# A change to a kernel

A Trainium2 kernel in raw Bass. Each change is traced through the code before it is run; then its result is given, and at the end why.

## The inputs

From the reference program:

~~~python
D_MODEL = 1024
BATCH = 1
SEQ = 1024
DEPTH = 1
DEC_BATCH = 8
DEC_SEQ = 4
PAST_LEN = 1024
PAGE_SIZE = 128
HEAD_DIM = 64
NSA_HEADS = 8
NSA_GROUPS = 2
NSA_HPG = NSA_HEADS // NSA_GROUPS
RET_HEADS = 4
RET_DK = 64
RET_DV = 64
MEM_HEADS = 4
N_MEM = 256
CMP_BLK = 32
CMP_STRIDE = 16
CMP_HID = 256
SLC_BLK = 64
N_SEL = 16
WINDOW = 512
Q_BLK = 128
RET_CHUNK = 128
N_EXPERTS = 32
TOP_K = 4
D_FF = 1024
SWIGLU_LIMIT = 7.0
SWIGLU_ALPHA = 1.702
MOE_BLK = 128
EPS = 1e-6
NEG = -1e30
BIG = 1e9
ROPE_BASE = 10000.0
SLC_RATIO = SLC_BLK // CMP_STRIDE
CMP_OVL = CMP_BLK // CMP_STRIDE - 1
NSA_Q_COLS = NSA_HEADS * HEAD_DIM
NSA_KV_COLS = 2 * NSA_GROUPS * HEAD_DIM
NSA_GATE_COLS = 3 * NSA_HEADS
RET_QK_COLS = RET_HEADS * RET_DK
RET_V_COLS = RET_HEADS * RET_DV
MEM_Q_COLS = MEM_HEADS * HEAD_DIM
SPLIT_SIZES = (NSA_Q_COLS, NSA_KV_COLS, NSA_KV_COLS, NSA_KV_COLS, NSA_GATE_COLS,
               RET_QK_COLS, RET_QK_COLS, RET_V_COLS, RET_V_COLS, MEM_Q_COLS)
~~~

The reference program's inputs, by name, type and shape:

~~~text
x_prompt: float32 [1, 1024, 1024]
x_sample: float32 [8, 4, 1024]
mem_prompt: float32 [1, 256, 1024]
cache_cmp_kv: float32 [1, 80, 128, 2, 2, 64]
cache_slc_kv: float32 [1, 80, 128, 2, 2, 64]
cache_win_kv: float32 [1, 8, 512, 2, 2, 64]
state_ret: float32 [1, 8, 4, 64, 64]
cache_mem_kv: float32 [1, 8, 256, 2, 4, 64]
page_table: int32 [8, 8]
norm1_g: float32 [1, 1024]
w_in: float32 [1, 1024, 2584]
q_norm_g: float32 [1, 64]
k_norm_cmp_g: float32 [1, 64]
k_norm_slc_g: float32 [1, 64]
k_norm_win_g: float32 [1, 64]
cmp_pe_k: float32 [1, 32, 64]
cmp_w1_k: float32 [1, 2048, 256]
cmp_w2_k: float32 [1, 256, 64]
cmp_pe_v: float32 [1, 32, 64]
cmp_w1_v: float32 [1, 2048, 256]
cmp_w2_v: float32 [1, 256, 64]
ret_norm_g: float32 [1, 64]
mem_norm_g: float32 [1, 1024]
w_mem_kv: float32 [1, 1024, 512]
mem_q_norm_g: float32 [1, 64]
mem_k_norm_g: float32 [1, 64]
w_out: float32 [1, 1024, 1024]
norm2_g: float32 [1, 1024]
w_router: float32 [1, 1024, 32]
b_router: float32 [1, 32]
w_up: float32 [1, 32, 1024, 2048]
b_up: float32 [1, 32, 2048]
w_down: float32 [1, 32, 1024, 1024]
b_down: float32 [1, 32, 1024]
~~~

## The kernel

This version passes the check below. Parts that the changes do not touch are left out, as marked.

~~~python
import concourse.bass as bass
from concourse import mybir
from contextlib import ExitStack
ALU = mybir.AluOpType
ACT = mybir.ActivationFunctionType
AX = mybir.AxisListType
F32 = mybir.dt.float32
BF16 = mybir.dt.bfloat16
I32 = mybir.dt.int32
P = 128
D = 1024
KC = D // P
S = 1024
PT = S // P
DB, QS = 8, 4
SR = DB * QS
T = S + SR
NT = PT + 1
HD = 64
G, HPG = 2, 4
# ... lines 21 to 26 left out
NCMP = 63
# ... lines 28 to 32 left out
NE, TOPK, FF = 32, 4, 1024
# ... lines 34 to 40 left out
NG = -(-CAP // 32)
# ... lines 42 to 44 left out
PAD = 32 * NG
TROWS = -(-(T + PAD) // 256) * 256
def shape_tables():
# ... lines 48 to 87 left out
    ds = np.zeros((P, 4, SR))
# ... lines 89 to 112 left out
    at, packed = {}, []
# ... lines 114 to 153 left out
def phase_project(nc, k):
    i, o, at, C = k.i, k.o, k.at, k.C
    NA = NT + MT
    REST = (IN - 2048) // 4
# ... lines 158 to 161 left out
    with ExitStack() as ctx:
# ... lines 163 to 285 left out
        def _(pool):
            for t in range(NA):
                R, zz = rows(t), z[t % 2]
                pool.wait_ge(s_zev, zs(t + 1))
                if t < NT:
# ... lines 291 to 295 left out
                    nc.gpsimd.tensor_copy(k.gate[:R, t, :], zz[:R, CGT:CGT + 24]).then_inc(s_pool, 1)
# ... lines 297 to 306 left out
        def _(pe):
# ... lines 308 to 418 left out
            def keep_clock(n, out=None):
                for _ in range(n):
                    nc.tensor.matmul(sTp[:, 0, :] if out is None else out, ident, ident, start=True, stop=True)
# ... lines 422 to 435 left out
        def _(act):
# ... lines 437 to 444 left out
            def evict_z(t):
# ... lines 446 to 450 left out
                for n, (c0, cn) in enumerate(slices(t)):
# ... lines 452 to 461 left out
                    nc.scalar.copy(zz[:R, c0:c0 + cn], zp[s % 2][:R, :cn]).then_inc(s_zev, 1)
# ... lines 463 to 469 left out
            def evict_sample():
# ... lines 471 to 477 left out
                for n in range(4):
                    nc.scalar.copy(zz[:SR, 512 * n:512 * n + 512], zp[0][32 * n:32 * n + 32, :]).then_inc(s_zev, 1)
                evict_post(t - 1, 2)
                act.wait_ge(s_zmm, zs(t) + 6)
                for n in range(4):
                    c0 = 2048 + REST * n
                    ins = nc.scalar.copy(zz[:SR, c0:c0 + REST], zp[1][32 * n:32 * n + 32, :REST])
                ins.then_inc(s_zev, 2)
# ... lines 486 to 502 left out
            def evict_post(t, step):
# ... lines 504 to 506 left out
                if step == 2:
                    act.wait_ge(s_pt, g + 1)
                    if t >= NT:
                        nc.scalar.copy(k.mkT[:, :, (t - NT) * P:(t - NT + 1) * P], pt[g % 2][:, 0:2, :]).then_inc(s_ptev, 1)
# ... lines 511 to 514 left out
                    nc.scalar.copy(k.ksT[:, tk], q[:, 0, :R])
                    nc.scalar.copy(k.kwT[:, tk], q[:, 1, :R])
                    nc.scalar.activation(k.mqT[:, :, tk], q[:, 2:4, :R], ACT.Copy, scale=gq[:, 1:2]).then_inc(s_ptev, 1)
                if step == 3 and t < NT:
                    act.wait_ge(s_pt, g + 3)
                    nc.scalar.copy(k.rT[:, 0:4, :R], pt[g % 2][:, :, :R]).then_inc(s_ptev, 1)
                    act.wait_ge(s_pt, g + 4)
                    nc.scalar.copy(k.rT[:, 4:6, :R], pt[(g + 1) % 2][:, 0:2, :R]).then_inc(s_ptev, 1)
# ... lines 523 to 536 left out
        def _(dve):
            n_dc = [0]
            def link(ins):
                n_dc[0] += 1
                ins.then_inc(s_dc, 1)
                dve.wait_ge(s_dc, n_dc[0])
# ... lines 543 to 603 left out
            def retention_mask(t):
                dve.wait_ge(s_sT, t + 1)
                own = lambda ap, a: ap.rearrange("p (i a) n -> p a i n", a=2)[:, a]
                for a in range(2):
                    ins = nc.vector.tensor_tensor(own(sTm, a), (sTp, xT[1])[a][:, 0:2, :],
                                                  own(C[:, at["dmaskT"]].rearrange("p (h n) -> p h n", h=4), a), ALU.mult)
                ins.then_inc(s_sTm, 1)
            def retention_out(t):
                dve.wait_ge(s_o, t + 1)
                nc.vector.tensor_copy(k.oret[:, t, :], oR[:, 0:256])
                for pair in range(2):
                    for a in range(2):
                        own = slice(64 * a, 64 * a + 64)
                        state = Rbd[pair][own, own]
                        ins = nc.vector.scalar_tensor_tensor(out=state, in0=state, scalar=C[own, at["decay"]][:, pair:pair + 1],
                                                             in1=oR[own, 256 + 64 * pair:320 + 64 * pair], op0=ALU.mult, op1=ALU.add)
                ins.then_inc(s_R, 1)
# ... lines 621 to 648 left out
def phase_compress(nc, k):
    i, o, at, C, B = k.i, k.o, k.at, k.C, k.B
# ... lines 651 to 654 left out
    with ExitStack() as ctx:
# ... lines 656 to 662 left out
        after = [at_free(2048 * kv, 2048).rearrange("p (s q r x) -> p s q r x", s=2, q=16, r=8) for kv in range(2)]
# ... lines 664 to 702 left out
        s_bp, s_rc, s_tb, s_gn = sem("pe_bias_parts_copied"), sem("s_ret_out_copied"), sem("sample_tables_loaded"), sem("ret_gain_loaded")
# ... lines 704 to 719 left out
        def _(sp):
# ... lines 721 to 725 left out
            sp.dma_start(gain[:], i["ret_norm_g"].broadcast_to([P, HD])).then_inc(s_gn, 16)
# ... lines 727 to 745 left out
        def _(act):
            act.dma_start(k.value_w[0], wv[:, 0:12:2]).then_inc(s_w[1], 16)
            for op, gi, kv, *half in SEQ:
                nb = SRC[gi][1]
                if op == "T":
                    act.wait_ge(s_t, 2 * kv + 2)
                    nc.scalar.copy(by_phase(xT[kv][:, 1, :]), in_order(tp[(2 * kv + 1) % 3])).then_inc(s_te[1], 1)
                if (op, gi, kv) == ("T", 0, 1):
                    for done, value in k.z_stored:
                        act.wait_ge(done, value)
                    for R, ts in ((P, slice(0, PT)), (SR, slice(PT, NT))):
                        nc.scalar.activation(silu[:R, ts], k.rg[:R, ts], ACT.Sigmoid).then_inc(s_sg, 1)
                    load_pages(k, act, 1, BOTH, range(4), ACT_PAGES, s_xa[1])
                if op == "M":
# ... lines 760 to 766 left out
                    else:
# ... lines 768 to 770 left out
                        nc.scalar.copy(middle[n % 2][:], mid[n % 2]).then_inc(s_mc, 1)
# ... lines 772 to 924 left out
        def _(dve):
            n_dc = [0]
            def link(ins):
                n_dc[0] += 1
                ins.then_inc(s_dc, 1)
                dve.wait_ge(s_dc, n_dc[0])
            parts = ((P, slice(0, PT), 0, 4 * PT), (SR, slice(PT, NT), 4 * PT, 4 * NT))
# ... lines 932 to 947 left out
            def turned(kv):
# ... lines 949 to 1005 left out
            def gates():
                dve.wait_ge(s_sg, 2)
                dve.wait_ge(s_gn, 16)
# ... lines 1009 to 1021 left out
            for op, gi, kv, *half in SEQ:
# ... lines 1023 to 1028 left out
                if op == "T":
                    turned(kv)
# ... lines 1031 to 1066 left out
def phase_prompt(nc, k):
    i, o, at, C, B = k.i, k.o, k.at, k.C, k.B
# ... lines 1069 to 1103 left out
    with ExitStack() as ctx:
# ... lines 1105 to 1121 left out
        s_sc, s_nm, s_ex, s_p = sem("scores_done"), sem("neg_max_ready"), sem("exp_done"), sem("p_scaled")
# ... lines 1123 to 1132 left out
        def _(sp):
            for h in range(4):
                own = slice(64 * (h % 2), 64 * (h % 2) + 64)
# ... lines 1136 to 1147 left out
            sp.wait_ge(s_sc, ex_by[-1])
# ... lines 1149 to 1156 left out
        def _(pe):
            ident = C[:, at["ident"]]
            def scores(x):
                kind, qt, c = UNITS[x]
                q = slice(qt * P, qt * P + P)
# ... lines 1162 to 1176 left out
                else:
# ... lines 1178 to 1189 left out
                    else:
# ... lines 1191 to 1195 left out
                        for gg in range(G):
# ... lines 1197 to 1199 left out
                            if gg == 0:
                                mm.then_inc(s_sc, 1)
                mm.then_inc(s_sc, 1)
# ... lines 1203 to 1276 left out
        def _(act):
            def exponentials(x):
# ... lines 1279 to 1286 left out
                if kind == "M":
                    if qt:
                        act.wait_ge(s_t, last_step[("M", qt - 1, 0)] + 1)
                    for h in range(4):
                        c0 = 512 * (h % 2) + 256 * (h // 2)
                        ins = nc.scalar.activation(Pm[:, h, :], t[:, c0:c0 + 256], ACT.Exp, bias=nm[:, r, h:h + 1],
                                                   accum_out=den[:, r, h:h + 1])
                    ins.then_inc(s_ex, 1)
# ... lines 1295 to 1299 left out
                for g in range(G):
# ... lines 1301 to 1303 left out
                    ins = nc.scalar.activation(pbuf(qt, c)[:, g, b:b + w], src, ACT.Exp, bias=nm[:, r, g:g + 1],
                                               accum_out=den[:, r, g:g + 1])
                    if wide(x) or g:
                        ins.then_inc(s_ex, 1)
            def evict(y):
# ... lines 1309 to 1315 left out
                nc.scalar.copy(PTs[y % NPT][:w, 0:n], ptp[y % 2][:w, 0:n]).then_inc(s_te, 1)
            for t in range(NT):
                act.wait_ge(s_rt, t + 1)
                src = op[t % 2][:, 0:2 * P].rearrange("p (m x) -> p m x", m=2)[:, :, :rows(t)]
                nc.scalar.copy(k.mixT[:, 4:6, t * P:t * P + rows(t)], src).then_inc(s_re, 1)
            nc.scalar.activation(k.gate[:, 0:PT, :], k.gate[:, 0:PT, :], ACT.Sigmoid).then_inc(s_sg, 1)
            nc.scalar.activation(k.gate[:SR, PT, :], k.gate[:SR, PT, :], ACT.Sigmoid).then_inc(s_sg, 1)
# ... lines 1323 to 1330 left out
        def _(dve):
            n_dc = [0]
            def link(ins):
                n_dc[0] += 1
                ins.then_inc(s_dc, 1)
                dve.wait_ge(s_dc, n_dc[0])
            def maxima(x):
                kind, qt, c = UNITS[x]
                t, r = sc[x % 2], x % 4
                dve.wait_ge(s_sc, ex_by[x] - wide(x))
# ... lines 1341 to 1343 left out
                if kind == "C":
# ... lines 1345 to 1348 left out
                    ins = nc.vector.tensor_tensor(Pc[:], s3, bc(cst[:, 0, :], NCMP), ALU.add)
                elif kind == "M":
                    ins = red(nm[:, r, :].rearrange("p (i a) -> p a i", a=2), t[:].rearrange("p (a i n) -> p a i n", a=2, i=2))
                elif not wide(x):
                    ins = red(nm[:, r, 0:2], t[:].rearrange("p (g n) -> p g n", g=G)[:, :, 0:width(kind, qt)])
                else:
                    red(nm[:, r, 0:1], sc[0][:, 0:width(kind, qt)]).then_inc(s_nm, 1)
                    dve.wait_ge(s_sc, ex_by[x])
                    ins = red(nm[:, r, 1:2], sc[1][:, 0:width(kind, qt)])
                ins.then_inc(s_nm, 1)
            def scale(x):
# ... lines 1360 to 1362 left out
                if kind == "C":
                    link(nc.vector.tensor_reduce(cst[:, 1, :], Pc[:], AX.X, ALU.add))
                    link(nc.vector.reciprocal(cst[:, 1, :], cst[:, 1, :]))
                    branch = k.gate[:, qt, :].rearrange("p (g c x) -> p c g x", g=G, x=3)[:, :, :, 0]
# ... lines 1367 to 1370 left out
                    ins = nc.vector.tensor_tensor(Pc[:], Pc[:], bc(cst[:, 2, :], NCMP), ALU.mult)
                elif kind == "M":
                    link(nc.vector.reciprocal(rs[:, r, :], den[:, r, :]))
                    ins = nc.vector.tensor_tensor(Pm[:], Pm[:], bc(rs[:, r, :], 256), ALU.mult)
                else:
                    link(nc.vector.reciprocal(rs[:, r, 0:G], den[:, r, 0:G]))
                    w, b = width(kind, qt), base(kind)
                    for g in range(G):
                        p = pbuf(qt, c)[:, g, b:b + w]
                        gt = (g * HPG + c) * 3 + (1 if kind == "L" else 2)
                        ins = nc.vector.tensor_scalar(p, p, rs[:, r, g:g + 1], k.gate[:, qt, gt:gt + 1], ALU.mult, ALU.mult)
                ins.then_inc(s_p, 1)
            def output(n):
                qt = n // 2
                q = slice(qt * P, qt * P + P)
# ... lines 1386 to 1391 left out
            def spread_queries():
                dve.wait_ge(s_qz, 1)
                for st in range(2):
                    for g in range(G):
                        h = slice(64 * g, 64 * g + 64)
# ... lines 1397 to 1399 left out
                for a in range(2):
                    h = slice(64 * a, 64 * a + 64)
# ... lines 1402 to 1432 left out
def load_caches(eng, k, pool):
    for b in range(DB // 2):
        for pg in range(PAGES):
# ... lines 1436 to 1439 left out
            src = k.i["cache_slc_kv"][0, bass.ds(page, 1)].rearrange("o t k g d -> (o t) (k g d)")
# ... lines 1441 to 1448 left out
def load_w_out(eng, k, half, mix_loaded):
    wv = k.i["w_out"][0]
    c0 = slice(half * 512, half * 512 + 512)
# ... lines 1452 to 1455 left out
def phase_sample(nc, k):
    i, o, at, C, B = k.i, k.o, k.at, k.C, k.B
# ... lines 1458 to 1462 left out
    with ExitStack() as ctx:
# ... lines 1464 to 1491 left out
        def load_half(eng, c0, pages, loaded):
            for b in range(NB):
                for pg in pages:
                    n = (NB + b) * PAGES + pg
                    page = eng.value_load(k.pages[0:1, n:n + 1], min_val=0, max_val=i["cache_slc_kv"].shape[1] - 1)
                    src = i["cache_slc_kv"][0, bass.ds(page, 1)].rearrange("o t k g d -> (o t) (k g d)")
# ... lines 1498 to 1527 left out
        def _(pe):
# ... lines 1529 to 1569 left out
            def new_rows(st):
# ... lines 1571 to 1575 left out
                nc.tensor.matmul(sN[:, 128:152], B[:SR, at["rowsel"]][:, st * P:st * P + P], k.gate[:SR, PT, :],
# ... lines 1577 to 1687 left out
        def evict_keys(eng, copy, ch, e):
            for u in range(4):
# ... lines 1690 to 1695 left out
                copy(kT[:, ch % 2, u, :], tp[n % 3][:].rearrange("p a b -> p (a b)")).then_inc(s_te[e], 1)
        @block.scalar
        def _(act):
# ... lines 1699 to 1705 left out
            def turned_p(st):
                act.wait_ge(s_pt, 6 * st + 3)
                nc.scalar.copy(PTs[:, 0, :], tp[1][:].rearrange("p a b -> p (a b)")).then_inc(s_pe[1], 1)
            load_memory(act, k, (6, 7))
            exponential(Pr[:, CM:], sN[:, 64:64 + NCMP], nm[:, 0, 0:1], den[:, 0, 0:1], 1)
            for ch in range(5):
                evict_keys(act, nc.scalar.copy, ch, 1)
# ... lines 1713 to 1722 left out
            for ch in range(5, 8):
                evict_keys(act, nc.scalar.copy, ch, 1)
# ... lines 1725 to 1728 left out
        def _(dve):
            n_dc = [0]
            def link(ins):
                n_dc[0] += 1
                ins.then_inc(s_dc, 1)
                dve.wait_ge(s_dc, n_dc[0])
# ... lines 1735 to 1799 left out
            def mix(st):
                dve.wait_ge(s_ot, 1 if st == 0 else 3)
                for g in range(G):
                    h = slice(64 * g, 64 * g + 64)
# ... lines 1804 to 1835 left out
            for a in range(2):
                h = slice(64 * a, 64 * a + 64)
# ... lines 1838 to 1853 left out
def phase_moe(nc, k):
    i, at, C, B = k.i, k.at, k.C, k.B
    with ExitStack() as ctx:
# ... lines 1857 to 1876 left out
        hot, M = sb("onehot", [P, 2, TOPK, NE]), sb("chosen", [P, NT, NE])
        v8, i8, f8 = sb("top8", [P, 8]), sb("top8_at", [P, 8], mybir.dt.uint32), sb("top4_at", [P, TOPK])
        gd, gs = sb("gate_exp", [P, 2, TOPK]), sb("gate_sum", [P, 2])
        pair = sb("token_gate", [P, PT, TOPK, 2])
        slot, hd = sb("slot", [P, NE]), sb("slot_hot", [P, TOPK, NE])
        dest, pair_s, dest_s = sb("dest", [P, PT, TOPK], I32), sb("token_gate_s", [P, 2]), sb("dest_s", [P, 1], I32)
# ... lines 1883 to 1885 left out
        slots0 = sb("first_slots", [P, 4])
        U = [nat.rearrange("p (h c n) -> p h c n", h=2, c=KC), k.early[:]]
        Dn = mix[:, 0:8 * D].rearrange("p (q c n) -> p q c n", q=2, c=4)
        got, turned = sb("slot_rows", [P, 2, 32, 2]), sb("slot_columns", [P, 2, 2, 32])
        idx, gate = sb("row_index", [P, 8 * NE], I32), k.rT[:].rearrange("p a b -> p (a b)")[:, 0:8 * NE]
        idx_n, gate_n, bu_n = sb("row_index_cur", [P, 4, 8], I32), sb("gates_cur", [P, 2, 8]), sb("b_up_cur", [P, 4, 16])
# ... lines 1892 to 1896 left out
        hT, yT = (old[:, n * KC * PAD:(n + 1) * KC * PAD].rearrange("p (c n) -> p c n", c=KC) for n in range(2))
# ... lines 1898 to 1902 left out
        ones_e, nb, inc, st, over, cap = (row(n) for n in range(6))
# ... lines 1904 to 1909 left out
        up = [op[0][j].rearrange("p (h n) -> p h n", h=2) for j in range(2)]
        dn = [op[1][j] for j in range(2)]
        spread = tp[0][:].rearrange("p a b -> p (a b)")
# ... lines 1913 to 1919 left out
        s_m, s_rk, s_e, s_ge, s_d, s_sc = (sem("chosen_ready"), sem("ranks_done"), sem("gate_diff"), sem("gate_exp_done"),
# ... lines 1921 to 1923 left out
        s_pc, s_fi, s_ri, s_pd = sem("partial_counts"), sem("first_expert_ready"), sem("gate_sum_inverted"), sem("sample_gates_ready")
        s_ct, s_pl, s_or = sem("rows_counted"), sem("places_ready"), sem("order_spread")
        s_b, s_bt, s_bc, s_n = sem("bias_loaded"), sem("bias_transposed"), sem("bias_ready"), sem("order_ready")
        s_u = [sem(f"up_piece_loaded{q}") for q in range(2)]
        s_wd = [sem(f"down_piece_loaded{q}") for q in range(2)]
        s_i0, s_hs = sem("first_slots_loaded"), sem("sample_h_stored")
        s_il, s_io, s_is, s_ix = sem("slots_loaded"), sem("block_slots_loaded"), sem("slots_spread"), sem("row_index_ready")
        s_tu, s_rp, s_gc, s_gn = sem("slots_turned"), sem("slots_replicated"), sem("gate_columns_ready"), sem("gates_cur_ready")
        s_z, s_ov = sem("buffers_zeroed"), sem("overflow_listed")
        s_xg, s_hT = [sem(f"rows_gathered{a}") for a in range(NG)], sem("rowsT_ready")
        s_bu, s_up, s_gl, s_ln, s_sg, s_gm, s_a = (sem("b_up_ready"), sem("up_done"), sem("glu_ready"), sem("lin_ready"),
# ... lines 1935 to 1947 left out
        s_ls, s_li, s_lg, s_le = sem("last_slots_loaded"), sem("last_rows_listed"), sem("last_rows_summed_loaded"), sem("last_rows_stored")
# ... lines 1949 to 1957 left out
        slots = k.slot_dram.rearrange("e r w -> (e r) w")
# ... lines 1959 to 1974 left out
        groups = lambda n: sum(groups_of[:n]) if isinstance(n, int) else 4 * n + (sum(groups_of) - 4 * NE)
        added = lambda n: sum(groups_of[:min(n, LAST)]) if isinstance(n, int) else 4 * n + (sum(groups_of[:LAST]) - 4 * NE)
        gathers = lambda a, n: sum(g > a for g in groups_of[:n]) if isinstance(n, int) else n + (sum(g > a for g in groups_of) - NE)
        block = ctx.enter_context(nc.Block())
        def need(eng, semaphore, value, absorb=False):
            if isinstance(value, int) and value <= 0:
                return
            eng.wait_ge(semaphore, value)
            if absorb and not isinstance(value, int):
# ... lines 1984 to 1995 left out
        def ordered_expert(eng, n):
            at_place = first[0:1, 0:1] if n == 0 else k.order[0:1, PLACES[n]:PLACES[n] + 1]
            return eng.value_load(at_place, min_val=0, max_val=NE - 1)
        def overflow_expert(eng, b):
            return eng.value_load(obe[0:1, bass.ds(b, 1)], min_val=0, max_val=NE - 1)
        def load_first_slots(eng, e, quads):
            src = k.slot_dram[bass.ds(e, 1), 0:P, 0:1].rearrange("o (a j) w -> (o j) a w", j=32)
            with nc.allow_non_contiguous_dma(reason="one list, small"):
                for q in quads:
                    eng.dma_start(slots0[32 * q:32 * q + 32, :].unsqueeze(2), src).then_inc(s_i0, 16)
        def load_slots(eng, h):
            eng.dma_start(got[:, h], k.slot_dram[16 * h:16 * h + 16, 0:256, :].rearrange("e (a i) w -> e a (i w)", i=32)).then_inc(s_il, 16)
        @block.sync
        def _(sp):
            wu = i["w_up"][0].rearrange("e (k p) (h q n) -> e p k h q n", p=P, h=2, q=2)
            wd = i["w_down"][0].rearrange("e (q k p) n -> e p q k n", p=P, q=2)
            pick = lambda ap, e: ap[bass.ds(e, 1)].rearrange("o p k n -> (o p) k n")
# ... lines 2013 to 2021 left out
            def load_up(e, q):
                for h in range(2):
                    sp.dma_start(U[q][:, h], pick(wu[:, :, :, h, q, :], e)).then_inc(s_u[q], 16)
# ... lines 2025 to 2036 left out
            for t in range(PT):
                if t + 2 < NT:
                    load_x(t + 2)
                if t == PT - 1:
                    sp.wait_ge(s_fi, 1)
                    e0 = ordered_expert(sp, 0)
                    load_up(e0, 0)
                sp.wait_ge(s_h, t + 1)
                sp.dma_start(k.acc_dram[t * P:t * P + P, :], x2[t % 2]).then_inc(s_st[t % 2], 16)
                sp.dma_start(k.h_dram[t * P:t * P + P, :], h[t % 2][:]).then_inc(s_st[t % 2], 16)
# ... lines 2047 to 2055 stand in the diff
                sp.wait_ge(s_xg[a], 16)
            load_up(e0, 1)
            for a in range(2, groups_of[0]):
                sp.wait_ge(s_xg[a], 16)
# ... lines 2060 to 2065 stand in the diff
                e = ordered_expert(sp, n)
                for q in range(2):
                    sp.wait_ge(s_up, 8 * n + 4 * q - 4)
                    load_up(e, q)
                sp.wait_ge(s_dn, 8 * n)
                load_down(e)
            def body(b):
                start = sp.value_load(obs[0:1, bass.ds(b, 1)], min_val=0, max_val=NE * TROWS - OB)
                need(sp, s_ix, b + NE, absorb=True)
                sp.dma_start(got_o[0:4], slots[bass.ds(start, OB), :].rearrange("(a i) w -> a i w", i=32)).then_inc(s_io, 16)
                e = overflow_expert(sp, b)
                for q in range(2):
                    need(sp, s_up, 8 * (b + NE) + 4 * q - 4)
# ... lines 2079 to 2088 left out
            sp.wait_ge(s_up, 8 * LAST + 4)
# ... lines 2090 to 2099 left out
        def _(pool):
            at_rows = lambda ap: bass.IndirectOffsetOnAxis(ap=ap, axis=0)
            def gather(n, index, ng):
                need(pool, s_hT, groups(n), absorb=True)
                for a in range(ng):
                    nc.gpsimd.indirect_dma_start(out=xg[:, a, :], out_offset=None, in_=h_quarters, in_offset=at_rows(index(a))).then_inc(s_xg[a], 16)
            def add_rows(n, index, ng):
                need(pool, s_acc, added(n) * 16, absorb=True)
                for a in range(ng):
                    need(pool, s_ys, added(n) + a + 1, absorb=True)
                    nc.gpsimd.indirect_dma_start(out=acc_quarters, out_offset=at_rows(index(a)), in_=ysb[:, a, :], in_offset=None,
                                                 compute_op=ALU.add).then_inc(s_acc, 16)
            for t in range(PT):
                pool.wait_ge(s_d, t + 1)
# ... lines 2114 to 2128 stand in the diff
            gather(1, placed(1), groups_of[1])
            pool.wait_ge(s_st[0], 32 * 4 + 64)
            for n in range(LAST):
                add_rows(n, placed(n), groups_of[n])
                if n + 2 < NE:
                    pool.wait_ge(s_ix, n + 3)
# ... lines 2135 to 2137 left out
            nc.gpsimd.indirect_dma_start(out=last_sum, out_offset=None, in_=k.acc_dram, in_offset=at_rows(last_idx[:, 0:1])).then_inc(s_lg, 16)
            pool.wait_ge(s_fin, 16 * NT)
            for h in range(2):
                pool.wait_ge(s_yT, 8 * LAST + 4 * (h + 1))
                half_row = last_sum[:, 512 * h:512 * h + 512]
                nc.gpsimd.indirect_dma_start(out=xp_halves, out_offset=at_rows(last_idx[:, 1 + h:2 + h]), in_=half_row, in_offset=None,
                                             bounds_check=2 * S - 1, oob_is_err=False).then_inc(s_le, 16)
                nc.gpsimd.indirect_dma_start(out=xs_halves, out_offset=at_rows(last_idx[:, 3 + h:4 + h]), in_=half_row, in_offset=None,
                                             bounds_check=2 * SR - 1, oob_is_err=False).then_inc(s_le, 16)
            def body(b):
                index = lambda a: idx_o[:, a:a + 1]
                need(pool, s_ix, b + NE + 1, absorb=True)
                gather(b + NE, index, 4)
                add_rows(b + NE, index, 4)
            def put_back():
                pool.wait_ge(s_pre, 1)
                nc.gpsimd.indirect_dma_start(out=k.acc_dram, out_offset=at_rows(last_idx[:, 0:1]), in_=last_base, in_offset=None).then_inc(s_prd, 16)
# ... lines 2155 to 2157 left out
        def _(pe):
# ... lines 2159 to 2225 left out
            def ranks(t):
                R = rows(t)
                pe.wait_ge(s_m, t + 1)
                if t >= 1:
                    pe.wait_ge(s_d, t)
                nc.tensor.matmul(rk[:R, 0:NE], ones[:, :R], before_me[:, t, :], start=True, stop=False)
                nc.tensor.matmul(rk[:R, 0:NE], B[:, at["before"]][:, :R], M[:, t, :], start=False, stop=True).then_inc(s_rk, 1)
            def keep_clock(n):
                for _ in range(n):
                    nc.tensor.matmul(op[0][0], ident, C[:, 0:512], start=True, stop=True)
# ... lines 2236 to 2246 left out
            for t in range(1, PT):
# ... lines 2248 to 2253 left out
                if t == PT - 1:
                    pe.wait_ge(s_d, t - 2)
# ... lines 2256 to 2276 left out
            pe.wait_ge(s_ss, 2 * PT + 1)
            nc.tensor.matmul(op[1][1][:, 64:65], quarters[:].rearrange("p q j -> p (q j)"), ss[:, PT:PT + 1], start=True, stop=True).then_inc(s_sq, 1)
            router_sample(1)
            keep_clock(2)
# ... lines 2281 to 2287 stand in the diff
                    mm = nc.tensor.matmul(first_list[32 * q:32 * q + 32], column_of[:, t, :], group_of[:, t, :], start=t == 0, stop=t == PT)
            mm.then_inc(s_fl, 1)
            ranks(PT)
            nc.tensor.matmul(op[1][0][:, 0:NE], ones[:], before_me[:, NT, :], start=True, stop=False)
# ... lines 2292 to 2294 left out
            keep_clock(1)
            pe.wait_ge(s_pl, 1)
            nc.tensor.matmul(op[1][1][:, 0:NE], number[:], hot32[:], start=True, stop=True).then_inc(s_or, 1)
            def spread_slots():
                pe.wait_ge(s_tu, 1)
                for q in range(4):
                    mm = nc.tensor.matmul(spread.rearrange("p (w h q j) -> p q h w j", w=2, h=2, q=4)[:, q], rep[:, q, :], turned[:],
                                          start=(q == 0), stop=(q == 3))
                mm.then_inc(s_rp, 1)
            def product(out, weights, rows_in, start, stop):
                if rows_in.shape[1] > PAIRED:
                    return nc.tensor.matmul(out, weights, rows_in, start=start, stop=stop)
                for y in range(2):
# ... lines 2308 to 2316 stand in the diff
                    for h in range(2):
                        w0 = (c % 4) * P
# ... lines 2319 to 2325 stand in the diff
                    pe.wait_ge(s_wd[1], n * 16 + 16)
                    pe.wait_ge(s_yT, n * 8)
                    pe.wait_ge(s_ls, 32)
                    for half_of in range(2):
                        c0 = slice(512 * half_of, 512 * half_of + 512)
                        nc.tensor.matmul(dn[half_of][:], ones[0:1, :], last_bias[:, c0], start=True, stop=False)
                        for kk in range(KC):
                            if half_of == 0:
                                pe.wait_ge(s_a, n * 8 + kk + 1)
                            mm = nc.tensor.matmul(dn[half_of][:], aT[:, kk, :P], Dn[:, kk // 4, kk % 4, c0],
                                                  start=False, stop=(kk == KC - 1))
                        mm.then_inc(s_dn, 4)
                    return
                for d in range(8):
                    if d == 0:
                        need(pe, s_wd[0], n * 16 + 16)
                        need(pe, s_wd[1], n * 16 + 16)
                    need(pe, s_yT, n * 8 + max(d - 1, 0))
                    for kk in range(KC):
                        if d == 0:
# ... lines 2346 to 2352 stand in the diff
        @block.scalar
        def _(act):
            def square(t, n):
                act.wait_ge(s_x2, 2 * t + 1 + n)
# ... lines 2357 to 2364 left out
            def evict(t):
                for y in range(2):
# ... lines 2367 to 2369 left out
                    nc.scalar.copy(hT_e[:, 4 * y:4 * y + 4, :], tp[y][:]).then_inc(s_te, 1)
                if t < PT - 1:
                    act.wait_ge(s_ra, t + 1)
                    nc.scalar.copy(partial, rp[:, P:2 * P]).then_inc(s_rb, 1)
# ... lines 2374 to 2397 left out
            nc.scalar.copy(hT_e[:, 0, :], tp[0][:, 0, :]).then_inc(s_te, 1)
# ... lines 2399 to 2405 left out
            act.wait_ge(s_ri, 1)
            for j in range(TOPK):
                last = nc.scalar.activation(pair_s[SR * j:SR * j + SR, 1:2], gd[:SR, PT % 2, j:j + 1], ACT.Copy,
                                            scale=gs[:SR, PT % 2:PT % 2 + 1])
# ... lines 2410 to 2419 stand in the diff
                    nc.scalar.activation(ysb[:, a, :], ysb[:, a, :], ACT.Copy, scale=gate(a)).then_inc(s_ys, 1)
# ... lines 2421 to 2428 stand in the diff
                nc.scalar.copy(bd[:], k.bdT[:, bass.ds(e * 8, 8)]).then_inc(s_bd, 1)
# ... lines 2430 to 2435 stand in the diff
                if isinstance(n, int) and n == LAST:
                    return
                need(act, s_bd, n + 1)
                need(act, s_yr, added(n), absorb=True)
# ... lines 2440 to 2446 stand in the diff
                    act.wait_ge(s_n, 1)
                body(n, RUN_WIDTHS[n], ordered_expert(act, n), n - 1 if n else None)
            def store_rows(before):
                for m, t in enumerate(ORDER):
# ... lines 2451 to 2458 left out
        def _(dve):
# ... lines 2460 to 2462 left out
            def link(ins):
                n_dc[0] += 1
                ins.then_inc(s_dc, 1)
                dve.wait_ge(s_dc, n_dc[0])
# ... lines 2467 to 2490 left out
            def choose(t):
# ... lines 2492 to 2499 left out
                V.tensor_scalar(gd[:R, t % 2, :], v8[:R, 0:TOPK], v8[:R, 0:1], None, ALU.subtract).then_inc(s_e, 1)
                link(V.tensor_copy(f8[:R], i8[:R, 0:TOPK]))
                link(V.tensor_tensor(hot[:R, t % 2], ex[:R].unsqueeze(1).broadcast_to([R, TOPK, NE]), bc(f8[:R], NE), ALU.is_equal))
# ... lines 2503 to 2508 left out
            def destinations(t):
# ... lines 2510 to 2512 left out
                link(V.tensor_tensor(hd[:R], hot[:R, t % 2], slot[:R].unsqueeze(1).broadcast_to([R, TOPK, NE]), ALU.mult))
                if t < PT:
# ... lines 2515 to 2517 left out
                    V.tensor_scalar(pair[:, t, :, 1], gd[:, t % 2, :], gs[:, t % 2:t % 2 + 1], None, ALU.mult).then_inc(s_d, 1)
                else:
                    with nc.allow_low_precision(reason="whole numbers, summed in float32"):
                        for j in range(TOPK):
                            last = V.tensor_reduce(dest_s[SR * j:SR * j + SR], hd[:SR, j, :], AX.X, ALU.add)
                    last.then_inc(s_d, 1)
# ... lines 2524 to 2533 left out
            def first_columns(e):
                V.tensor_copy(of_first, M[:, :, bass.ds(e, 1)].rearrange("p t o -> p (t o)"))
                V.tensor_copy(before_first, before_me[:, 0:NT, bass.ds(e, 1)].rearrange("p t o -> p (t o)")).then_inc(s_fc, 1)
                link(V.tensor_tensor(tok_first, M[:, :, bass.ds(e, 1)].rearrange("p t o -> p (t o)"), tok_f, ALU.mult))
# ... lines 2538 to 2550 left out
            V.tensor_copy(pair[:, :, :, 0], bc(k.tok[:, 0:PT], TOPK))
            for j in range(TOPK):
                V.tensor_copy(pair_s[SR * j:SR * j + SR, 0:1], k.tok[:SR, PT:NT])
# ... lines 2554 to 2599 left out
            e0 = ordered_expert(dve, 0)
            choose(PT)
            dve.wait_ge(s_m, NT)
            first_columns(e0)
# ... lines 2604 to 2607 left out
            V.tensor_scalar(idx_first, first_list, 4.0, C[:, at["quarter"]], ALU.mult, ALU.add).then_inc(s_fx, 1)
# ... lines 2609 to 2619 left out
            def take_x(n, ng):
                for a in range(ng):
                    need(dve, s_xg[a], 16 * gathers(a, n + 1), absorb=True)
                    V.transpose(hT[:, :, 32 * a:32 * a + 32], xg[:, a, :].rearrange("p (c j) -> p c j", c=KC)).then_inc(s_hT, 1)
# ... lines 2624 to 2628 left out
            def prepare(n, e):
                if n >= 4:
                    dve.wait_ge(s_acc, 16 * added(n - 3))
                V.tensor_copy(idx_n[:, n % 4], idx[:, bass.ds(e * 8, 8)]).then_inc(s_ix, 1)
                V.tensor_copy(bu_n[:, n % 4], k.buT[:, bass.ds(e * 16, 16)]).then_inc(s_bu, 1)
            def body(n, N, bu, behind=None):
                need(dve, s_bu, n + 1)
                last_one = isinstance(n, int) and n == LAST
                if last_one:
                    give_y(behind, groups_of[behind])
                for c in range(8):
                    b = c % 2
                    need(dve, s_up, n * 8 + c + 1)
                    V.tensor_scalar(gl[:, b, :N], up[b][:, 0, :N], bu[:, c:c + 1], LIMIT, ALU.add, ALU.min).then_inc(s_gl, 1)
                    V.tensor_scalar(ln[:, b, :N], up[b][:, 1, :N], bu[:, 8 + c:9 + c], 1.0 - LIMIT, ALU.add, ALU.max).then_inc(s_ln, 1)
                    need(dve, s_sg, n * 8 + c + 1)
                    V.tensor_tensor(gm[:, b, :N], gl[:, b, :N], sg[:, b, :N], ALU.mult).then_inc(s_gm, 1)
# ... lines 2646 to 2651 stand in the diff
                        give_y(behind, groups_of[behind])
# ... lines 2653 to 2658 stand in the diff
                square = lambda ap: ap.unsqueeze(1).broadcast_to([P, NE, NE])
                link(V.tensor_tensor(ob, square(k.key[:]), bc(k.key[:], NE), ALU.is_gt))
                link(V.tensor_reduce(st, ob, AX.X, ALU.add))
                V.tensor_scalar(cap, st, -4.0, 180.0, ALU.mult, ALU.add)
# ... lines 2663 to 2687 left out
            def columns_of(n_is, mine, rows_in, columns, everywhere, index):
                for w in range(2):
                    ins = V.transpose(columns[:, w, :], rows_in[:, :, w])
                ins.then_inc(s_is, 1)
                need(dve, s_is, n_is + 1, absorb=mine)
                for q in range(4):
                    ins = V.tensor_copy(everywhere[32 * q:32 * q + 32], columns[:])
                ins.then_inc(s_is, 1)
                need(dve, s_is, n_is + 2, absorb=mine)
                V.tensor_scalar(index[:], everywhere[:, 0], 4.0, C[:, at["quarter"]], ALU.mult, ALU.add).then_inc(s_ix, 1)
# ... lines 2698 to 2712 left out
                    if loaded > 16:
                        dve.wait_ge(s_fin, 16 * NT)
                    V.tensor_copy(in_order(natural[t][:R]), stored(summed[t][:R])).then_inc(s_nat, 1)
            dve.wait_ge(s_n, 1)
# ... lines 2717 to 2736 stand in the diff
                    overflow_list()
                    last_rows()
            rows_in_order(16, ORDER[5:])
            dve.wait_ge(s_lg, 16)
            link(V.tensor_copy(in_order(last_base), stored(last_sum)))
            for n in range(2):
                c0 = slice(512 * n, 512 * n + 512)
# ... lines 2744 to 2746 left out
            def block_body(b):
# ... lines 2748 to 2752 left out
                V.tensor_copy(bu_o[:], k.buT[:, bass.ds(e * 16, 16)]).then_inc(s_bu, 1)
# ... lines 2754 to 2759 left out
def program(nc, i, o, at):
    k = Ctx()
    k.i, k.o = i, o
    with ExitStack() as ctx:
# ... lines 2764 to 2772 left out
        k.at = {n: slice(a, a + w) for n, (a, w) in at.items()}
# ... lines 2774 to 2777 left out
        k.C = sb("tables_sb", [P, i["tables_a"].shape[1]])
        k.tok = sb("tokens_sb", [P, NT], I32)
        k.logits = sb("logits", [P, 6, NE])
        k.cnt, k.key, k.order = sb("expert_rows", [P, NE]), sb("size_key", [P, NE]), sb("expert_order", [P, NE], I32)
        k.buT, k.bdT = sb("b_up_T", [P, NE * 16]), sb("b_down_T", [P, NE * 8])
        k.early = sb("w_up0", [P, 2, KC, 512])
        with ExitStack() as att:
# ... lines 2785 to 2791 left out
            k.gate = sb("gate", [P, NT, 24])
# ... lines 2793 to 2825 left out
            with ExitStack() as dec:
                k.nat = dec.enter_context(nc.sbuf_tensor("cache_rows", [P, DB // 2, PAGES, 256], F32))
# ... lines 2828 to 2855 left out
def kernel(**inputs):
# ... lines 2857 to 2861 left out
    (tables_a, tables_b), at, tokens, slots = shape_tables()
# ... lines 2863 to 2868 left out
    given["empty_slots"] = slots
# ... lines 2870 to 2877 left out
~~~

## The check

Each version is built for the chip and then run in the instruction-level simulator with its race detector on. The run must end, and the outputs must be finite and agree with the reference within bounds. A version can fail by a data race, a semaphore race, a deadlock, NaN or inf, wrong values, a read of memory that it has not written, or a refusal by the build. The simulator fills memory that was never written with NaN and refuses most reads of bytes that still belong to an earlier tile. The race detector takes semaphore waits and drains, with what follows from them, as order. Queue order serves between TensorE's matmuls and transposes, except in the row-tile case below; on another engine it does not order a compute instruction's write after an earlier compute instruction's read, whatever the distance. It also counts as data races, when nothing orders them, two engines on one PSUM bank and 32-partition quadrant, reads included; two matmuls from different row tiles of one tiling mode into one bank and quadrant; and two Pool instructions in which different Q7 cores both read or both write the same 16 partitions, the cores being counted from each operand's start partition. A wait on an engine's compute instruction covers its earlier compute instructions. Most reads of SBUF or PSUM bytes last written under another tensor's name are refused, padding included.

## Change 1, to the kernel above

~~~diff
--- before.py
+++ after.py
@@ -2047,9 +2047,6 @@
             sp.wait_ge(s_h, NT)
             for b in range(4):
                 sp.dma_start(k.h_dram[S:T, 256 * b:256 * b + 256], h[0][32 * b:32 * b + 32, 0:256]).then_inc(s_hs, 16)
-            sp.wait_ge(s_sc, 16 * (PT * TOPK + 1))
-            load_first_slots(sp, e0, (0, 1))
-            load_slots(sp, 0)
             for b in range(4):
                 sp.dma_start(k.acc_dram[S:T, 256 * b:256 * b + 256], x2[0][32 * b:32 * b + 32, 0:256]).then_inc(s_st[0], 16)
             for a in range(2):
@@ -2060,6 +2057,7 @@
             load_down(e0)
             sp.wait_ge(s_n, 1)
             last = ordered_expert(sp, LAST)
+            sp.wait_ge(s_sc, 16 * (PT * TOPK + 1))
             sp.dma_start(last_slots, k.slot_dram[bass.ds(last, 1), 0:P, :].rearrange("o p w -> (o p) w")).then_inc(s_ls, 16)
             sp.dma_start(last_bias, i["b_down"][0][bass.ds(last, 1), :]).then_inc(s_ls, 16)
             for n in range(1, NE):
@@ -2114,15 +2112,15 @@
                 for j in range(TOPK):
                     nc.gpsimd.indirect_dma_start(out=slots, out_offset=at_rows(dest[:, t, j:j + 1]),
                                                  in_=pair[:, t, j, :], in_offset=None).then_inc(s_sc, 16)
-            pool.wait_ge(s_d, NT)
-            pool.wait_ge(s_pd, 1)
-            nc.gpsimd.indirect_dma_start(out=slots, out_offset=at_rows(dest_s[:]), in_=pair_s[:], in_offset=None).then_inc(s_sc, 16)
             placed = lambda n: (lambda a: idx_n[:, n % 4, a:a + 1])
             pool.wait_ge(s_st[0], 32 * 4)
             pool.wait_ge(s_st[1], 32 * 4)
             pool.wait_ge(s_hs, 64)
             pool.wait_ge(s_fx, 1)
             gather(0, lambda a: idx_first[:, a:a + 1], groups_of[0])
+            pool.wait_ge(s_d, NT)
+            pool.wait_ge(s_pd, 1)
+            nc.gpsimd.indirect_dma_start(out=slots, out_offset=at_rows(dest_s[:]), in_=pair_s[:], in_offset=None).then_inc(s_sc, 16)
             nc.gpsimd.memset(yT, 0.0)
             nc.gpsimd.memset(got_o[:], 0.0).then_inc(s_z, 1)
             pool.wait_ge(s_ix, 2)
@@ -2281,7 +2279,6 @@
             pe.wait_ge(s_fc, 1)
             nc.tensor.matmul(first_ranks, ones[:], before_first, start=True, stop=False)
             nc.tensor.matmul(first_ranks, B[:, at["before"]], of_first, start=False, stop=True).then_inc(s_fr, 1)
-            keep_clock(3)
             pe.wait_ge(s_fh, 1)
             for t in range(NT):
                 for q in range(4):
@@ -2308,9 +2305,24 @@
                     own = slice(64 * y, 64 * y + 64)
                     mm = nc.tensor.matmul(out[own], weights[:, own], rows_in, start=start, stop=stop)
                 return mm
+            def first_chunks():
+                pe.wait_ge(s_u[0], 32)
+                for side in range(2):
+                    rows_in = slice(64 * side, 64 * side + 64)
+                    pe.wait_ge(s_hT, 2 * side + 2)
+                    for c in range(2):
+                        for h in range(2):
+                            w0 = c * P
+                            for kk in range(KC):
+                                mm = product(up[c][:, h, rows_in], U[0][:, h, kk, w0:w0 + P], hT[:, kk, rows_in], kk == 0, kk == KC - 1)
+                        if side == 1:
+                            mm.then_inc(s_up, 1)
             def expert(n, N):
+                first_one = isinstance(n, int) and n == 0
+                if first_one:
+                    first_chunks()
                 need(pe, s_hT, groups(n + 1))
-                for c in range(8):
+                for c in range(2 if first_one else 0, 8):
                     if c % 4 == 0:
                         need(pe, s_u[c // 4], 32 * n + 32)
                     need(pe, s_ln, n * 8 + max(c - 1, 0))
@@ -2319,7 +2331,7 @@
                         for kk in range(KC):
                             mm = product(up[c % 2][:, h, :N], U[c // 4][:, h, kk, w0:w0 + P], hT[:, kk, :N], kk == 0, kk == KC - 1)
                     mm.then_inc(s_up, 1)
-                    if isinstance(n, int) and n == 0 and c == 0:
+                    if isinstance(n, int) and n == 0 and c == 3:
                         spread_slots()
                 if isinstance(n, int) and n == LAST:
                     pe.wait_ge(s_wd[0], n * 16 + 16)
@@ -2346,7 +2358,7 @@
                             need(pe, s_a, n * 8 + kk + 1)
                         mm = product(dn[d % 2][:, :N], Dn[:, kk // 4, kk % 4, d * P:d * P + P], aT[:, kk, :N], kk == 0, kk == KC - 1)
                     mm.then_inc(s_dn, 1)
-            keep_clock(9)
+            keep_clock(3)
             for n in range(NE):
                 expert(n, RUN_WIDTHS[n])
             overflow(pe, lambda b: expert(b + NE, OB))
@@ -2410,10 +2422,13 @@
             last.then_inc(s_pd, 1)
             nc.scalar.activation(spare[:, 1:2], eps[:], ACT.Sigmoid)
             act.wait_ge(s_sc, 16 * (PT * TOPK + 1))
-            load_first_slots(act, ordered_expert(act, 0), (2, 3))
-            load_slots(act, 1)
-            act.wait_ge(s_ix, 2)
-            nc.scalar.copy(gate, spread[:, 8 * NE:16 * NE]).then_inc(s_gc, 1)
+            load_first_slots(act, ordered_expert(act, 0), range(4))
+            for h_ in range(2):
+                load_slots(act, h_)
+            def gate_columns():
+                act.wait_ge(s_ix, 2)
+                nc.scalar.copy(gate, spread[:, 8 * NE:16 * NE]).then_inc(s_gc, 1)
+                act.wait_ge(s_gc, 1)
             def scaled(n, gate, ng):
                 for a in range(ng):
                     need(act, s_yr, added(n) + a + 1)
@@ -2421,8 +2436,9 @@
             placed = lambda n: (lambda a: gate_n[:, n % 2, a:a + 1])
             def body(n, N, e, behind=None):
                 need(act, s_yT, n * 8)
-                if isinstance(n, int):
-                    nc.scalar.copy(gate_n[:, n % 2], gate[:, bass.ds(e * 8, 8)]).then_inc(s_gn, 1)
+                own_gates = lambda: nc.scalar.copy(gate_n[:, n % 2], gate[:, bass.ds(e * 8, 8)]).then_inc(s_gn, 1)
+                if isinstance(n, int) and n > 0:
+                    own_gates()
                 if isinstance(n, int) and n == LAST:
                     act.wait_ge(s_gn, behind + 1)
                     scaled(behind, placed(behind), groups_of[behind])
@@ -2430,6 +2446,9 @@
                 for c in range(8):
                     need(act, s_gl, n * 8 + c + 1)
                     nc.scalar.activation(sg[:, c % 2, :N], gl[:, c % 2, :N], ACT.Sigmoid, scale=ALPHA).then_inc(s_sg, 1)
+                    if isinstance(n, int) and n == 0 and c == 2:
+                        gate_columns()
+                        own_gates()
                     if behind is not None and c == 2 and n < LAST:
                         act.wait_ge(s_gn, behind + 1)
                         scaled(behind, placed(behind), groups_of[behind])
@@ -2440,7 +2459,6 @@
                 for d in range(8):
                     need(act, s_dn, n * 8 + d + 1)
                     nc.scalar.activation(yT[:, d, :N], dn[d % 2][:, :N], ACT.Identity, bias=bd[:, d:d + 1]).then_inc(s_yT, 1)
-            act.wait_ge(s_gc, 1)
             act.wait_ge(s_z, 1)
             for n in range(NE):
                 if n == 1:
@@ -2646,6 +2664,8 @@
                     need(dve, s_gm, n * 8 + c + 1)
                     V.scalar_tensor_tensor(out=aT[:, c, :N], in0=ln[:, b, :N], scalar=1.0 + LIMIT, in1=gm[:, b, :N],
                                            op0=ALU.min, op1=ALU.mult).then_inc(s_a, 1)
+                    if isinstance(n, int) and n == 0 and c == 2:
+                        row_lists()
                     if last_one and c in (5, 6):
                         rows_in_order(16, (ORDER[0:3], ORDER[3:5])[c - 5])
                     if behind is not None and c == 1 and not last_one:
@@ -2653,6 +2673,18 @@
                         if N < RUN_WIDTHS[behind]:
                             dve.wait_ge(s_yr, added(behind + 1))
                             link(V.memset(yT[:, :, N:RUN_WIDTHS[behind]], 0.0))
+            def row_lists():
+                dve.wait_ge(s_i0, 64)
+                V.tensor_scalar(idx_n[:, 0, 0:4], slots0[:], 4.0, C[:, at["quarter"]], ALU.mult, ALU.add).then_inc(s_ix, 1)
+                dve.wait_ge(s_il, 32)
+                for h_ in range(2):
+                    for w_ in range(2):
+                        ins = V.transpose(turned[:, h_, w_, :], got[:, h_, :, w_])
+                ins.then_inc(s_tu, 1)
+                dve.wait_ge(s_rp, 1)
+                link(V.tensor_scalar(idx[:], spread[:, 0:8 * NE], 4.0, C[:, at["quarter"]], ALU.mult, ALU.add))
+                prepare(1, e1)
+                prepare(2, ordered_expert(dve, 2))
             def overflow_list():
                 V.memset(nb, 0.0)
                 V.memset(ones_e, 1.0)
@@ -2717,20 +2749,10 @@
             e1 = ordered_expert(dve, 1)
             V.tensor_copy(bu_n[:, 0], k.buT[:, bass.ds(e0 * 16, 16)]).then_inc(s_bu, 1)
             take_x(0, groups_of[0])
-            dve.wait_ge(s_i0, 64)
-            V.tensor_scalar(idx_n[:, 0, 0:4], slots0[:], 4.0, C[:, at["quarter"]], ALU.mult, ALU.add).then_inc(s_ix, 1)
-            dve.wait_ge(s_il, 32)
-            for h_ in range(2):
-                for w_ in range(2):
-                    ins = V.transpose(turned[:, h_, w_, :], got[:, h_, :, w_])
-            ins.then_inc(s_tu, 1)
-            dve.wait_ge(s_rp, 1)
-            link(V.tensor_scalar(idx[:], spread[:, 0:8 * NE], 4.0, C[:, at["quarter"]], ALU.mult, ALU.add))
-            prepare(1, e1)
             for n in range(NE):
                 if n:
                     take_x(n, groups_of[n])
-                if n + 2 < NE:
+                if 0 < n < NE - 2:
                     prepare(n + 2, ordered_expert(dve, n + 2))
                 body(n, RUN_WIDTHS[n], bu_n[:, n % 4], n - 1 if n else None)
                 if n == 1:
~~~

### Trace

1. The hunks in order.
- SP drops its `s_sc` wait, `load_first_slots(sp, e0, (0, 1))` and `load_slots(sp, 0)`, and waits for `s_sc` before loading `last_slots` instead.
- Pool moves the sample scatter (`dest_s`, `pair_s`, `s_d`, `s_pd`) behind `gather(0)`.
- PE drops `keep_clock(3)`, adds `first_chunks` (U[0], hT, up[0], up[1], `s_u[0]`, `s_hT`, `s_up`), starts expert 0 at c=2, moves `spread_slots` from c=0 to c=3, and cuts `keep_clock(9)` to 3.
- ACT issues all of the slot loads. `gate_columns` and `own_gates` move into body 0 after c=2, and the early `s_gc` wait moves with them.
- DVE moves the index work into `row_lists` after c=2 of body 0, `prepare(1)` and `prepare(2)` included. The loop condition becomes `0 < n < NE - 2`.

2. Do the slot loads still total what is waited for? `load_first_slots` issues one DMA per quad: 4 × 16 = 64, and DVE waits `s_i0` for 64. `load_slots` runs for h_=0 and 1: 32, and DVE waits `s_il` for 32. Both follow ACT's `act.wait_ge(s_sc, 16 * (PT * TOPK + 1))`, which is 16·33 = 528. That is the full total of 32 prompt scatters and one sample scatter, so every slot row has landed. SP's read of `last_slots` has the same wait of 528 directly before it. No other printed SP load between the old and new wait reads `slot_dram`.

3. Can Pool's new order close a cycle? Pool now waits for `s_st[0]` 128, `s_st[1]` 128, `s_hs` 64 and `s_fx` 1, then gathers, and only then waits for `s_d` NT and `s_pd`. `s_fx` comes from DVE after `choose(PT)` and `first_columns`, and PE feeds it `s_fr` and `s_fl` before `ranks(PT)`. None of the printed lines there needs the sample scatter. ACT increments `s_pd` before its `s_sc` wait. SP no longer depends on `s_sc` at this point. The scatter therefore issues and ACT goes on.

4. Can `s_st[0]` at 128 be met by wrong increments, now that SP's sample stores into `acc_dram` are not held by `s_sc`? The prompt tiles 0, 2, 4 and 6 give 4·32 = 128, and the sample stores add 64. SP issues the latter after `sp.wait_ge(s_h, NT)`. h[0] and x2[0] for tile 8 reuse the buffers whose stores for tile 6 raise this semaphore. The wait before that reuse is in left-out lines. In the old order Pool's wait at 128 also came after the scatter that released SP, so it could equally overlap the sample stores. The edit adds no new kind of overlap here. The later wait at 32·4+64 still guards `add_rows`.

5. What does the earlier `gather(0)` no longer imply? `s_xg` formerly implied `s_d` NT and `s_pd`; now it no longer does, though it still implies `s_fx`. SP uses it to release `load_up(e0, 1)` into `k.early` and `load_down(e0)` into the `mix` area. The work between `s_fx` and `s_d` NT is `ranks(PT)`, which reads ones, before_me, B and M, and `destinations(PT)`, which in its printed lines reads hot, slot and hd. The printed allocations show hot, M, slot, hd and dest_s as tensors of their own. Where before_me and xg lie is left out; nothing printed makes them overlap those loads.

6. `first_chunks`, by hand. PE waits for `s_u[0]` 32, which two DMAs of 16 supply. Side 0 waits for `s_hT` 2, so groups a=0 and 1 have filled hT columns 0:64. PE writes up[0] and up[1], both h halves, columns 0:64. Side 1 waits for `s_hT` 4 and writes columns 64:128. Does the start flag harm side 0? By the Trainium skill's PSUM page, `first_mm` clears bits over the bank and quadrants, not data. Each 8-step kk loop ends before the next starts, and the two halves into which `product` may split it lie in different quadrants, so no open sum loses its bits, and finished columns stay.

7. Are widths right? The loop assumes four groups. groups_of[0] is not printed. `slots0` has four columns and fills `idx_n[:, 0, 0:4]`, so add_rows(0) can use at most four. A value below four would leave `s_hT` at 3 and hang PE, but the 128-row first list fits four. The printed lines give no sign of a smaller one.

8. Does DVE read a half-filled or still written bank? `s_up` 1 comes after side 1 of c=0, with both sides and both h done. PE then writes up[1], another bank. `s_up` 2 follows. At c=2 PE needs `s_ln` 1, so up[0] has been read (gl precedes ln on DVE). c=3 needs `s_ln` 2. c=4 waits for `s_u[1]` 32. c=7 needs 6. Expert 0 still gives eight increments, so SP's threshold of 4 for n=1, q=0 means that U[0] is free.

9. Are up[0] and up[1] free of older readers when only `s_hT` 2 has been met? DVE's first two transposes stand after all its earlier PSUM reads, and a wait covers those. Groups 2 and 3 touch only xg and hT columns 64:128, disjoint from what PE reads on side 0. The removed and shortened `keep_clock` calls only wrote throwaway values to op[0][0], and nothing waits on them.

10. The triangle at c=2. DVE does chunks 0, 1 and 2 and then enters `row_lists`. It raises `s_ix` to 1 and `s_tu` to 1, then waits for `s_rp` 1. PE finishes chunk 3, needing only `s_ln` 2, then runs `spread_slots`, which waits for `s_tu`: met, so `s_rp` rises. ACT, after sigmoid 2, waits for `s_ix` 2. DVE supplies that in `prepare(1, e1)` after the linked idx. DVE needs nothing from ACT meanwhile, since sigmoid 2 precedes `gate_columns`. There is no cycle. Had `spread_slots` stood after c=4, `s_ln` 3 would also have been available.

11. PSUM bank of spread: PE writes, DVE reads after `s_rp`, ACT reads columns 256:512 after `s_ix` 2. The DVE read is linked before that increment, so the ACT and DVE reads do not overlap. `gate` is then waited for by `act.wait_ge(s_gc, 1)` before `own_gates` reads it. This gives `s_gn` 1. n=1 raises it to 2 and waits for only 1 before `scaled(0)`; gate_n[:, 0] is written long before.

12. Indices and counts. `s_ix` reads 1, 2, 3 after `row_lists`; the loop for n=1..29 prepares 3..31, giving 32 in all. Pool's wait for 2 before gather(1) and for n+3 before gather(n+2) match. `s_bu` is 1 at body 0, then 2 and 3. `prepare(4)` occurs at n=2 with its `s_acc` wait for added(1), as before. e1 is assigned before the loop calls `row_lists`. `idx` is linked before `prepare` reads it.

13. Operands: DVE transposes and scalar operations are the same ones moved. The new matmuls are [128, 64] outputs in one bank over the full K. `product` may split them into column halves 0:64 and 64:128 in one row tile, which the check allows. The slot loads on ACT are plain DMAs of a form it already issued.

14. Weighing. No fault was found in the printed lines. The riskiest new access is side 0's read of hT columns 0:64 together with the early write of up[1], closed by `pe.wait_ge(s_hT, 2 * side + 2)`. What remains open is groups_of[0] being four, and buffers that alias in left-out lines and were formerly protected by `s_d` NT before `gather(0)`. The forecast is a pass.

Verdict before the run: it passes the check (chance of passing: 80 in 100).

### Result

The version passed the check. It also gave the right result on a Trainium2 chip.

## Why change 1 passed

A near version failed with a data race:

~~~text
RaceCondition: Single-core race (core 0)
READ(slot_tokens_gates) without proper synchronization with prior op WRITE(slot_tokens_gates) that updates slots_scattered to 528, but this READ only waited on slots_scattered >= 512 since its last clear or decrement (1 increments before that are not counted). Both are SDMA packets (numbered per (queue, engine) ring, over the whole run, in the order their producers registered them): prior is packet #121 on SWDGE queue 0 (qPoolDynamic) engine 1; current is packets on HWDGE queue of SP (qSPDynamicHW) engines 0,1,2,3,4,5,6,7,8,9,10,11,12,13,14,15 (#246 on engine 0): different DMA queues, and noth [cut]
[cut]
~~~

From that version to this one:

~~~diff
--- before.py
+++ after.py
@@ -2058,4 +2058,5 @@
             sp.wait_ge(s_n, 1)
             last = ordered_expert(sp, LAST)
+            sp.wait_ge(s_sc, 16 * (PT * TOPK + 1))
             sp.dma_start(last_slots, k.slot_dram[bass.ds(last, 1), 0:P, :].rearrange("o p w -> (o p) w")).then_inc(s_ls, 16)
             sp.dma_start(last_bias, i["b_down"][0][bass.ds(last, 1), :]).then_inc(s_ls, 16)
~~~

The weak place is SP's load of `last_slots`. The change removes `sp.wait_ge(s_sc, 16 * (PT * TOPK + 1))` together with `load_first_slots(sp, e0, (0, 1))` and `load_slots(sp, 0)`. That wait had also covered the later read of `k.slot_dram` into `last_slots`. Pool's sample scatter now comes after `gather(0, ...)`, so SP's waits on `s_xg` and `s_n` say nothing about it.

PT * TOPK is 32, so the prompt scatters bring `s_sc` to 512 and the sample scatter brings it to 528. The line set before the load again demands 528.

The near version differs by that line alone. Its message names a READ of `slot_tokens_gates` on SP's queue against the WRITE that takes `slots_scattered` to 528, with only 512 waited for. That is the `last_slots` load against the scatter through `dest_s`. The deciding rule is in the message, and the DMA skill page agrees: a DMA that reads what an earlier one wrote must wait for its completion semaphore, since queues do not order them.

The rest holds by counts. `s_i0` reaches 64 and `s_il` 32. `first_chunks` waits for `s_hT` 2 and 4, and `spread_slots` follows chunk 3, which needs only `s_ln` 2.

The trace in hindsight. The forecast was right. Step 2 decided it: it computed 528, found that wait directly before SP's `last_slots` read, and saw no slot read by SP in between. The near version's race is at just this place, though step 14 ranked the side 0 access of `first_chunks` as riskiest.

Steps 4, 5 and 9 rested partly on left-out lines (reuse of the sample buffers, places of aliased tensors, older readers of the banks), and step 7 took `groups_of[0]` as four from a 128-row list. The pass settles these for the simulated run: PE did not hang on `s_hT` 4 and no race was reported. The chip run gave the right result, which alone does not prove each ordering.

To carry over. When a semaphore wait is removed along with the loads beside it and the DMA write it covered is issued later, list every later read of the same DRAM tensor on that engine and check that each still waits for the full count, the last scatter included.
